# A change to a kernel

A Trainium2 kernel in raw Bass. Each change is traced through the code before it is run; then its result is given, and at the end why.

## The inputs

From the reference program:

~~~python
D_MODEL = 2048
BATCH = 1
SEQ = 256
DEPTH = 1
MEM_LEN = 256
RMS_EPS = 1e-6
DN_HEAD_DIM = 128
DN_WIDTH = D_MODEL // 2
DN_HEADS = DN_WIDTH // DN_HEAD_DIM
DN_CONV = 4
DN_CHUNK = 64
RW_HEAD_DIM = 64
RW_WIDTH = D_MODEL - DN_WIDTH
RW_HEADS = RW_WIDTH // RW_HEAD_DIM
RW_DECAY_LORA = 64
RW_AAA_LORA = 64
RW_GATE_LORA = 128
RW_GN_EPS = 64e-5
DN_COLS = 4 * DN_WIDTH + 2 * DN_HEADS
RW_COLS = 3 * RW_WIDTH + RW_DECAY_LORA + RW_AAA_LORA + RW_GATE_LORA
IN_COLS = DN_COLS + RW_COLS
XA_HEADS = 4
XA_HEAD_DIM = 128
XA_WIDTH = XA_HEADS * XA_HEAD_DIM
FFN_HIDDEN = 4 * D_MODEL
GROUP_WIDTH = 128
HEAD_DIM = 128
D_GMLP = D_MODEL // 4
D_SB = D_MODEL // 4
D_MIX = D_GMLP + D_SB
N_GMLP_GROUPS = D_GMLP // GROUP_WIDTH
N_SB_HEADS = D_SB // HEAD_DIM
N_MIX_GROUPS = D_MIX // GROUP_WIDTH
D_IN = 2 * D_GMLP + 3 * D_SB
SPLIT_POINTS = (D_GMLP, 2 * D_GMLP, 2 * D_GMLP + D_SB, 2 * D_GMLP + 2 * D_SB)
CHUNK = 128
Q_BLOCK = 128
N_GROUPS = 4
EXPERTS_PER_GROUP = 8
TOP_K = 2
def setup_inputs(seed=0):
    out = dict(first_inputs(seed))
    for name, value in second_inputs(seed + 1).items():
        if name != "x":
            out[name + "_2"] = value
    return out
def setup_inputs(seed=0):
    import zlib
    import numpy as np
    out = dict(_drawn_inputs(seed))
    spreads = {}
    factors = {'dn_norm_w': 4.649,
     'rw_w2': 8.0,
     'rw_a2': 3.218,
     'rw_k_k': 5.137,
     'rw_k_a': 4.595,
     'rw_ln_w': 5.496,
     'rw_ln_b': 6.326,
     'xa_norm_w': 8.0,
     'mem_norm_w': 8.0,
     'ffn_norm_w': 2.835,
     'norm1_g_2': 6.053,
     'gm_norm_g_2': 8.0,
     'gm_bs_2': 4.02,
     'q_norm_g_2': 8.0,
     'k_norm_g_2': 8.0,
     'out_norm_g_2': 5.765,
     'norm2_g_2': 4.299,
     'b_group_2': 8.0,
     'b_route_2': 8.0}
    for name, (base, spread) in spreads.items():
        noise = np.random.default_rng([zlib.crc32(name.encode()), seed]).standard_normal(out[name].shape)
        drawn = base * np.exp(spread * noise) if base else spread * noise
        out[name] = jnp.asarray(drawn.astype(out[name].dtype))
    for name, factor in factors.items():
        out[name] = (out[name] * factor).astype(out[name].dtype)
    return out
~~~

## The kernel

This version passes the check below. Parts that the changes do not touch are left out, as marked.

~~~python
from contextlib import ExitStack
import numpy as np
import concourse.bass as bass
from concourse import mybir
F32 = mybir.dt.float32
F32R = mybir.dt.float32r
ALU = mybir.AluOpType
ACT = mybir.ActivationFunctionType
AX = mybir.AxisListType
P = 128
D = 2048
T = 256
TT = T // P
KC = D // P
UNIT_KC = 8
COLS = 512
UNIT = UNIT_KC * COLS
# ... lines 18 to 31 left out
GROUPS, PER_GROUP = 4, 8
EXPERTS = GROUPS * PER_GROUP
ROWS = 32
# ... lines 35 to 40 stand in the diff
STREAM, _at = {}, 0
for _name, _units in (("dn", 16), ("rw", 12), ("lora", 1), ("w_out", 8), ("xk", 2), ("xv", 2), ("xq", 2),
# ... lines 43 to 45 left out
UNITS = _at
# ... lines 47 to 51 left out
    COL[_name] = (_at, _n)
    _at += _n
# ... lines 54 to 60 stand in the diff
CONST, _at = {}, 0
for _name, _n in (("ident", P), ("ones", P), ("tri_le", P), ("tri_gt", P), ("before", TT * T), ("index", PER_GROUP),
# ... lines 63 to 75 left out
        self.rows = 8
class Steps:
    def __init__(self, eng, sem):
        self.eng, self.sem, self.n, self.turn, self.per = eng, sem, 0, None, 0
    def step(self, ins):
        ins.then_inc(self.sem, 1)
        self.n += 1
    def value(self):
        return self.n if self.turn is None else self.turn * self.per + self.n
    def settle(self):
        self.eng.wait_ge(self.sem, self.value())
# ... lines 87 to 93 left out
def load_unit(k, sp, unit, slot):
    src = k.stream[unit] if isinstance(unit, int) else k.stream[bass.ds(unit, 1)].rearrange("a p n -> (a p) n")
    sp.dma_start(k.ring[:, slot].rearrange("p k n -> p (k n)"), src).then_inc(k.loaded[slot], 16)
def col(k, name, n=0):
    at, count = COL[name]
# ... lines 99 to 101 left out
    at, count = COL[name]
    return k.cols[:, at:at + count]
def const(k, name):
    at, n = CONST[name]
    return k.consts[:, at:at + n] if at < N_KEPT else k.mixer_consts[:, at - N_KEPT:at - N_KEPT + n]
def bank(k, b):
    return k.psum[:, b, :]
def features(a):
    return a[:].rearrange("p t n -> p (t n)").rearrange("p (c t) -> p c t", t=T)
def norm_turn(nc, k, src, dst, scale, bias=None, sync=None, await_src=None):
# ... lines 112 to 118 left out
    with nc.Block(no_gpsimd_drain=True) as block:
        if sync is not None:
            @block.sync
            def _(sp):
                sync(sp)
# ... lines 124 to 153 left out
        def _(dve):
# ... lines 155 to 163 left out
            for c in range(TURNED):
                turned = dve.scalar_tensor_tensor(dst[:, c, :], chunk(c), scale(c), factors, ALU.mult, ALU.mult)
# ... lines 166 to 219 left out
        k, at = self.k, self.at
# ... lines 221 to 235 left out
        k, at = self.k, self.at
# ... lines 237 to 246 left out
class SplitRows:
# ... lines 248 to 256 left out
    def weights(self, g, p):
        unit = self.first + 2 * g + 2 * p // UNIT_KC
        row = 2 * p % UNIT_KC
# ... lines 260 to 269 left out
        k, at, n = self.k, self.at, self.PIECES
# ... lines 271 to 286 left out
        k, at, n = self.k, self.at, self.PIECES
# ... lines 288 to 308 left out
def token_group(k, pe, units, lhs, chunks, tile, wait=True):
# ... lines 310 to 314 left out
    for n, (u, row, at_col) in enumerate(units):
# ... lines 316 to 348 left out
    with nc.Block(no_gpsimd_drain=True) as block:
# ... lines 350 to 444 left out
class Modulation:
    RAWS, BANK, COLUMN_SECTIONS, FOLDS = 3, 3, 4, (4, 6, 9, 11)
    def __init__(self, k, io, sums, cols, sb, sem):
        self.k, self.io, self.sums, self.cols = k, io, sums, cols
        self.raw = sb("mod_raw", [P, self.RAWS, D])
# ... lines 450 to 517 left out
        at, n = (8, n) if n < 4 else (0, n - 4) if n < 8 else (16, n - 8)
# ... lines 519 to 647 left out
    first, _ = STREAM["dn"]
    f0 = dn.f0 = k.ft
    with nc.Block(no_gpsimd_drain=True) as block:
        @block.sync
        def _(sp):
            with sp.Fori(0, 3) as i:
                for j in range(4):
                    sp.wait_ge(k.ft_done, i * 8 + f0 + 4 * (j // 2 + 1))
                    load_unit(k, sp, i * 4 + first + SLOTS + j, (first + j) % SLOTS)
            for j in range(12, 16):
                load_next(k, sp, first + j, k.ft_done, f0 + 4 * (j // 2 + 1))
        @block.tensor
        def _(pe):
            dn.gates(pe)
            with pe.Fori(0, 3) as i:
                for m in range(8):
                    tiles.product(pe, m, turn=i)
            for m in range(24, 32):
                tiles.product(pe, m)
                dn.pe_after(pe, m)
# ... lines 668 to 729 left out
    at = qkvz[:, 0:16, :].rearrange("p (a h) t -> p a h t", a=2)
# ... lines 731 to 738 left out
    with nc.Block(no_gpsimd_drain=True) as block:
# ... lines 740 to 803 left out
def deltanet_chain(nc, k, dn, Xs, Us, bufs, out):
# ... lines 805 to 817 left out
    def over(a):
# ... lines 819 to 821 left out
    with nc.Block(no_gpsimd_drain=True) as block:
# ... lines 823 to 871 left out
        def _(dve):
# ... lines 873 to 893 left out
            for g in range(2):
                dve.wait_ge(k.pe_sem, on_pe[f"ks{g}"])
                for h in range(4):
                    row = dn.v_tm[1][:, 4 * g + h, :]
# ... lines 898 to 926 left out
    with nc.Block(no_gpsimd_drain=True) as block:
        @block.tensor
        def _(pe):
            for n, (pieces, _) in enumerate(jobs):
                if n >= 8:
                    pe.wait_ge(k.turn_taken, n0 + n - 7)
                for h, piece in enumerate(pieces):
                    mm = pe.transpose(bank(k, n % 8)[:, h * P:(h + 1) * P], piece, const(k, "ident"))
                mm.then_inc(k.turned, 1)
        @block.scalar
        def _(act):
            for n, (pieces, dst) in enumerate(jobs):
                if n % 2 == 0 or n >= 0:
                    act.wait_ge(k.turned, n0 + n + 1)
                    act.activation(dst, bank(k, n % 8)[:, 0:len(pieces) * P].rearrange("p (h n) -> p h n", n=P),
                                   ACT.Copy).then_inc(k.turn_taken, 1)
    k.turns += len(jobs)
def rwkv_project(nc, k, tiles, u, mix):
    first, _ = STREAM["rw"]
    lora, _ = STREAM["lora"]
    f0 = k.ft
    s = k.dve_steps
    with nc.Block(no_gpsimd_drain=True) as block:
        @block.sync
        def _(sp):
            with sp.Fori(0, 2) as i:
                for j in range(4):
                    sp.wait_ge(k.ft_done, i * 8 + f0 + 4 * (j // 2 + 1))
                    load_unit(k, sp, i * 4 + first + SLOTS + j, (first + j) % SLOTS)
            for j in range(8, 11):
                load_next(k, sp, first + j, k.ft_done, f0 + 4 * (j // 2 + 1))
        @block.tensor
        def _(pe):
            with pe.Fori(0, 3) as i:
                for m in range(8):
                    tiles.product(pe, m, turn=i)
            pe.wait_ge(k.loaded[lora % SLOTS], 16 * (lora // SLOTS + 1))
            w = k.ring[:, lora % SLOTS].rearrange("p k n -> p (k n)").rearrange("p (k n) -> p k n", n=2 * P)
            for m in range(2):
                pe.wait_ge(k.ft_free, f0 + 24 + m + 1)
                for c in range(KC):
                    mm = pe.matmul(bank(k, m)[:, 0:T], w[:, c, m * P:(m + 1) * P], u[:, c, :],
                                   start=(c == 0), stop=(c == KC - 1))
                mm.then_inc(k.ft_done, 1)
        @block.scalar
        def _(act):
            tiles.input_high(act, u)
            with act.Fori(0, 3) as i:
                for m in range(8):
                    tiles.high(act, m, (0, 1), turn=i)
        @block.vector
        def _(dve):
# ... lines 979 to 983 left out
            def shift(ps, less, mu, now, later):
# ... lines 985 to 1032 left out
    with nc.Block(no_gpsimd_drain=True) as block:
# ... lines 1034 to 1165 left out
def rwkv_round(nc, k, t, Xs, Ys, AR, B, K, v_tm, b_tms, k_tms, groups, Rs, Us, ys, tmps, state, gate, out):
# ... lines 1167 to 1175 left out
    def over(a):
# ... lines 1177 to 1180 left out
    with nc.Block(no_gpsimd_drain=True) as block:
        @block.tensor
        def _(pe):
            for n, src in enumerate((B, K)):
                for half in halves:
                    for q in range(2):
                        if n:
                            pe.wait_ge(k.dve_sem, masked0 + 4 * half + 2 * q + 2)
                        for h in range(4 * q, 4 * q + 4):
                            c = 4 * half + h // 2
                            mm = pe.matmul(bank(k, 4 * half + 2 * q + h % 2)[:, (h // 2 % 2) * T:(h // 2 % 2) * T + T],
                                           src[rows(h), c, ts], AR[rows(h), c, t].rearrange("p a n -> p (a n)"),
                                           start=True, stop=True)
                        mm.then_inc(k.rw_quad, 1)
# ... lines 1195 to 1221 left out
    with nc.Block(no_gpsimd_drain=True) as block:
# ... lines 1223 to 1327 left out
    with nc.Block(no_gpsimd_drain=True) as block:
        @block.sync
        def _(sp):
            with sp.Fori(0, 2) as i:
                for j in range(4):
                    sp.wait_ge(k.tt_done, i * 4 + t0 + 2 * (j // 2 + 1))
                    load_unit(k, sp, i * 4 + first + SLOTS + j, (first + j) % SLOTS)
        @block.tensor
        def _(pe):
            with pe.Fori(0, 2) as i:
                for g in range(2):
                    rows.group(pe, g, turn=i)
        @block.scalar
        def _(act):
            rows.input_high(act, mixed)
            with act.Fori(0, 2) as i:
                for g in range(2):
                    rows.high(act, g, range(8), turn=i)
# ... lines 1346 to 1361 left out
def cross_attention(nc, k, x, scope_sb, mem, h_t, mem_t, mem_in):
# ... lines 1363 to 1376 left out
    spare = bank(k, 4 + (t0 + 2) % 4)
# ... lines 1378 to 1381 left out
    with nc.Block(no_gpsimd_drain=True) as block:
        @block.sync
        def _(sp):
            for part, sem, value in (("xk", k.ft_done, f0 + 4), ("xv", k.tt_done, t0 + 2), ("xq", k.ft_done, f0 + 8)):
                for j in range(2):
                    load_next(k, sp, STREAM[part][0] + j, sem, value)
            for j in range(2):
                load_next(k, sp, STREAM["xo"][0] + j, k.tt_done, o0 + 8)
# ... lines 1390 to 1523 left out
        def _(dve):
# ... lines 1525 to 1544 left out
            for c in range(KC):
                if c % 2 == 0:
                    dve.wait_ge(k.turned, turns + c // 2 + 1)
                row = dve.scalar_tensor_tensor(h_t[:, c, :], turned(c), col(k, "xa_norm", c), factors, ALU.mult, ALU.mult)
# ... lines 1549 to 1571 left out
class TwoLayers:
# ... lines 1573 to 1579 left out
        self.raw = sb(name + "_raw", [P, raws, HALF])
# ... lines 1581 to 1588 left out
    def at(self, e, per, c=0):
# ... lines 1590 to 1595 left out
    def load(self, sp, e, j):
        number, slot = self.number(e, j), self.slots(j)[0]
# ... lines 1598 to 1614 left out
def load_weights(two, sp, beside=None):
    def step(e, halves):
        for j in halves:
            sp.wait_ge(two.lo_done, two.at(e, two.per, j - two.downs - two.raws + 1))
            two.load(sp, e, j)
            if beside is not None:
                beside(e, j)
# ... lines 1622 to 1624 left out
def high_part(two, k, act, t0, e, j):
    raw, part = two.slots(j)
    per, downs, before = two.per, two.downs, j - two.parts
# ... lines 1628 to 1642 left out
def low_part(two, dve, e, j):
    raw, part = two.slots(j)
# ... lines 1645 to 1648 left out
    f0, t0, at = k.ft, k.tt, two.at
# ... lines 1650 to 1691 left out
class Ffn:
    RAWS, HIGHS, LOWS = 4, 3, 3
# ... lines 1694 to 1696 left out
        self.raw = sb("ffn_raw", [P, self.RAWS, HALF])
# ... lines 1698 to 1718 left out
    def load(self, sp, number):
        slot = number % self.RAWS
# ... lines 1721 to 1746 left out
    with nc.Block(no_gpsimd_drain=True) as block:
        @block.scalar
        def _(act):
            act.activation(u_hi[:], u[:], ACT.Copy).then_inc(k.act_sem, 1)
            act.activation(mod.c_silu[:], cols_of(k, "c"), ACT.Silu)
        @block.vector
        def _(dve):
            dve.wait_ge(k.act_sem, k.act_n + 1)
            dve.tensor_tensor(u_lo[:], u[:], u_hi[:].bitcast(F32), ALU.subtract)
    k.act_n += 1
    order = f.order()
    with nc.Block(no_gpsimd_drain=True) as block:
        @block.sync
        def _(sp):
            for i in range(mod.RAWS):
                mod.load(sp, i)
            for number in range(f.RAWS, len(order)):
                sp.wait_ge(f.low, number - f.RAWS + 1)
                f.load(sp, number)
                mod.loads_with(sp, number)
# ... lines 1767 to 1854 left out
    with nc.Block(no_gpsimd_drain=True) as block:
        @block.sync
        def _(sp):
            sp.dma_start(weight[:], io["final_norm"]).then_inc(k.small_in, 16)
        @block.tensor
        def _(pe):
            for n in range(8):
                pe.matmul(bank(k, n), const(k, "ones"), gates[:, n // 4, n % 4 * COLS:(n % 4 + 1) * COLS], start=True,
                          stop=True).then_inc(k.mod_rows, 1)
        @block.scalar
        def _(act):
            for t in range(TT):
                act.activation(squares, x[:, t, :], ACT.Square, accum_out=k.ssq[:, t:t + 1]).then_inc(k.act_sem, 1)
                act.wait_ge(k.act_sem, k.act_n + t + 1)
            act.activation(k.rms[:], k.ssq[:], ACT.Sqrt, bias=k.eps[:, 0:1], scale=1.0 / D).then_inc(k.act_sem, 1)
            for n in range(8):
                act.wait_ge(k.mod_rows, n + 1)
                act.activation(gates[:, n // 4, n % 4 * COLS:(n % 4 + 1) * COLS], bank(k, n), ACT.Copy)
# ... lines 1873 to 1887 left out
def second_mixer(nc, k, io, x, h_t, gate, scope_sb, sem, make_router):
    s = k.dve_steps
    first, _ = STREAM["w_in_2"]
# ... lines 1891 to 1895 left out
    rows = SplitRows(k, first, lambda n, shape, dtype: split.enter_context(nc.sbuf_tensor(n, shape, dtype)), "in_2")
    spare = h_t[:].rearrange("p c t -> p (c t)")
    squares = spare[:, 0:3 * TT * COLS].rearrange("p (t n) -> p t n", t=TT)
    proj_summed, proj_root = sem("proj_summed"), sem("proj_root")
    with nc.Block(no_gpsimd_drain=True) as block:
        @block.sync
        def _(sp):
            sp.dma_start(ws[:], io["gm_ws"]).then_inc(k.small_in, 16)
            sp.dma_start(gm_norm[:], io["gm_norm"]).then_inc(k.small_in, 16)
            for j in range(10):
                load_next(k, sp, first + j, k.tt_done, t0 + 2 * (j // 2 + 1))
        @block.tensor
        def _(pe):
            for g in range(5):
                rows.group(pe, g)
# ... lines 1911 to 1960 left out
    router = make_router()
# ... lines 1962 to 1966 left out
    before, out_norm = const(k, "before"), cols_of(k, "out_norm")
# ... lines 1968 to 1976 left out
    with nc.Block(no_gpsimd_drain=True) as block:
        @block.sync
        def _(sp):
            router.load(sp, io)
# ... lines 1981 to 2067 left out
        def _(dve):
# ... lines 2069 to 2124 left out
            for t in range(TT):
                dve.tensor_tensor(y[:, t, 4:8], bank(k, t).rearrange("p (g n) -> p g n", n=P),
                                  y_ssq[:, t, 4:8].unsqueeze(2).broadcast_to([P, 4, P]), ALU.mult).then_inc(y_scaled, 1)
# ... lines 2128 to 2134 left out
    with nc.Block(no_gpsimd_drain=True) as block:
        @block.sync
        def _(sp):
            for j in range(4):
                load_next(k, sp, first + j, k.tt_done, t0 + 2 * (j + 1))
        @block.tensor
        def _(pe):
            for n in range(4):
                token_group(k, pe, unit_rows(first + n, MIX_GROUPS), y_t, range(MIX_GROUPS), t0 + 2 * n)
        @block.vector
        def _(dve):
            s.eng = dve
            for n in range(8):
                dve.wait_ge(k.tt_done, t0 + n + 1)
                own = slice((n // 2) * COLS, (n // 2 + 1) * COLS)
                dve.tensor_tensor(gated[:, n % 4, :], bank(k, 4 + (t0 + n) % 4), gate[:, own], ALU.mult)\
                   .then_inc(k.tt_free, 1)
                dve.wait_ge(k.tt_free, 4 + t0 + n + 1)
                s.step(dve.tensor_tensor(x[:, n % 2, own], x[:, n % 2, own], gated[:, n % 4, :], ALU.add))
            s.settle()
    k.tt += 8
    return router
class Router:
    ROWS = 64
    LANDED = 144
    def __init__(self, k, sb, scale, shift):
        self.k, self.scale, self.shift = k, scale, shift
        self.sorting = Sorting(sb)
        self.w, self.b = sb("w_route", [P, KC, 36]), sb("b_route", [1, 36])
        self.w_norm, self.offsets = sb("w_route_norm", [P, KC, self.ROWS]), sb("route_offsets", [P, 36])
        self.pick = sb("route_pick", [P, 36])
    def load(self, sp, io):
        sp.dma_start(self.w[:], io["w_route"]).then_inc(self.k.small_in, 16)
        sp.dma_start(self.b[:], io["b_route"]).then_inc(self.k.small_in, 16)
        sp.dma_start(self.sorting.const[:], io["sorting"]).then_inc(self.k.small_in, 16)
    def offset(self, pe, ps):
        pe.wait_ge(self.k.small_in, self.LANDED)
# ... lines 2172 to 2174 left out
    def prepare(self, dve, ps):
        dve.wait_ge(self.k.small_in, self.LANDED)
# ... lines 2177 to 2182 left out
class Sorting:
    ORDER = [n for i in range(MOE_SPARE) for n in (2 * i, EXPERTS + i, 2 * i + 1)]
    def __init__(self, sb):
# ... lines 2186 to 2192 stand in the diff
        return self.const[:, at:at + n]
def route(nc, k, x, x_t, xn_hi, router, scope_sb, first_loads):
    s, sorting = k.dve_steps, router.sorting
# ... lines 2196 to 2205 left out
    both, any_of = scope_sb("both", [P, TT, 2, EXPERTS]), scope_sb("any_of", [P, TT, EXPERTS])
    over, tiles = scope_sb("over", [P, 7]), scope_sb("tiles", [P, 1])
    wide = scope_sb("tiles_wide", [P, P])
    passed, at = scope_sb("passed", [P, EXPERTS]), scope_sb("expert_at", [P, 1])
    tables = scope_sb("tables", [P, TT, 3, EXPERTS])
    found, of_row = scope_sb("found", [P, TT, 2, 3, EXPERTS]), scope_sb("of_row", [P, TT, 2, 3])
# ... lines 2212 to 2217 left out
    with nc.Block(no_gpsimd_drain=True) as block:
        @block.sync
        def _(sp):
            first_loads(sp)
# ... lines 2222 to 2239 left out
        def _(act):
            for t in range(TT):
                act.activation(squares[:], x[:, t, :], ACT.Square, accum_out=k.ssq[:, t:t + 1]).then_inc(k.act_sem, 1)
                act.wait_ge(k.act_sem, on_act[f"square{t}"])
            act.activation(k.rms[:, 0:TT], k.ssq[:, 0:TT], ACT.Sqrt, bias=k.eps[:, 0:1], scale=1.0 / D).then_inc(k.act_sem, 1)
            act.wait_ge(k.dve_sem, on_dve["rstd"])
            for t in range(TT):
                act.activation(xn_hi[:, t, :], x[:, t, :], ACT.Copy, scale=k.rstd[:, t:t + 1])
# ... lines 2248 to 2276 left out
    with nc.Block(no_gpsimd_drain=True) as block:
        @block.vector
        def _(dve):
# ... lines 2280 to 2299 left out
            dve.tensor_tensor(w1[:], v[1][:], v[0][:], ALU.subtract).then_inc(k.moe_chosen, 1)
# ... lines 2301 to 2309 left out
            s.step(dve.tensor_tensor(over[rows], bank(k, 2)[rows, 0:7], sorting.of("steps")[rows], ALU.is_gt))
# ... lines 2311 to 2314 left out
            ranks = bank(k, 3)[:, 0:TT * EXPERTS].rearrange("p (t e) -> p t e", t=TT)
# ... lines 2316 to 2322 left out
                s.step(dve.scalar_tensor_tensor(tables[:, t, 2, :], before[:, 0:EXPERTS], float(ROWS), sorting.of("jump"),
                                                ALU.mult, ALU.add))
# ... lines 2325 to 2337 left out
            s.step(dve.scalar_tensor_tensor(sorting.slot[:], of_row[:, :, :, 0], -1.0, of_row[:, :, :, 1], ALU.add, ALU.add))
# ... lines 2339 to 2345 stand in the diff
            s.settle()
            s.step(dve.reciprocal(sorting.weight[:, :, 0], p_group[:]))
# ... lines 2348 to 2364 left out
        def _(act):
            act.wait_ge(k.moe_chosen, 1)
            act.activation(w1[:], w1[:], ACT.Exp).then_inc(k.act_sem, 1)
            for t in range(TT):
                act.activation(e4[:, t, :], e4[:, t, :], ACT.Exp, accum_out=total[:, t:t + 1]).then_inc(k.act_sem, 1)
    k.act_n += 3
class Experts:
    UNITS, STAGED = 3, 8
    def __init__(self, k, weights, sb, sem):
        self.k, self.weights = k, weights
        self.raw = sb("moe_raw", [P, 2, self.UNITS, UNIT])
        self.unit_in = [[sem(f"moe_unit_in{slot}_{u}") for u in range(self.UNITS)] for slot in range(2)]
        self.spare_in = [sem(f"moe_spare_in{u}") for u in range(self.UNITS)]
        self.used_up, self.used_down, self.parts = sem("moe_used_up"), sem("moe_used_down"), sem("moe_parts")
# ... lines 2379 to 2391 stand in the diff
    def landed(self, n, u):
        return (self.spare_in[u] if n % 3 == 1 else self.unit_in[self.slot(n)][u]), 16 * (n // 3 + 1)
    def load(self, sp, n, u):
        slot = self.slot(n)
        sp.dma_start(self.raw[:, slot, u], self.weights[self.UNITS * Sorting.ORDER[n] + u]).then_inc(self.unit_in[slot][u], 16)
    def load_spare(self, pool, n, u, at, filled):
        src = self.weights[bass.ds(at + u, 1)].rearrange("a p n -> (a p) n")
        pool.dma_start(self.raw[:, 0, u], src, cond=filled).then_inc(self.spare_in[u], 16)
    def free(self, eng, n, u):
        if u < 2:
            eng.wait_ge(self.used_up, 2 * n + u + 1)
        else:
            eng.wait_ge(self.used_down, n + 1)
    def first_loads(self, sp):
# ... lines 2406 to 2413 stand in the diff
    def folds(tile):
        return bank(k, 2 + tile % 2)[:, 0:4 * ROWS].rearrange("p (a c n) -> p a c n", a=2, c=2)
    def outs(tile):
        return bank(k, 4 + tile % 2)
    def gathers(piece):
# ... lines 2419 to 2432 stand in the diff
                at = pool.value_load(sorting.spare_of[i:i + 1, 0:1], min_val=0, max_val=e.UNITS * (EXPERTS - 1))
                filled = pool.value_load(sorting.filled[i:i + 1, 0:1], min_val=0, max_val=1)
# ... lines 2435 to 2440 stand in the diff
                quad, g = piece // 4, piece % 4
# ... lines 2442 to 2455 left out
            def up(tile, u):
                pe.wait_ge(*e.landed(tile, u))
                w = e.raw[:, e.slot(tile), u]
                for c in range(UNIT_KC):
                    q = c % 4
                    mm = pe.matmul(summed(tile)[strip(q), :], e.x_t[:, tile // 4 % 2, UNIT_KC * u + c, strip(tile % 4)],
                                   w[:, c * COLS:(c + 1) * COLS], start=u == 0 and c < 4, stop=u == 1 and c >= 4)
                mm.then_inc(e.used_up, 1)
            def fold(tile):
                pe.wait_ge(e.parts, tile + 1)
                if tile >= 2:
                    pe.wait_ge(e.hid_done, tile - 1)
                for a in range(2):
                    for c in range(2):
# ... lines 2470 to 2473 left out
            def down(tile):
                pe.wait_ge(e.hid_done, tile + 1)
                pe.wait_ge(*e.landed(tile, 2))
                if tile >= 2:
                    pe.wait_ge(e.y_done, tile - 1)
                w = e.raw[:, e.slot(tile), 2]
                for c in range(2):
                    for q in range(4):
# ... lines 2482 to 2487 stand in the diff
                shared_next, shared = tile % 3 == 0, tile % 3 == 1
# ... lines 2489 to 2501 left out
                if shared_next:
                    if tile:
                        down(tile - 1)
                    if tile + 4 < MOE_TILES:
                        gather(tile + 4, range(2))
# ... lines 2507 to 2512 stand in the diff
                        gather(tile + 4)
# ... lines 2514 to 2518 left out
        def _(act):
            def spread(piece):
# ... lines 2521 to 2524 left out
                for c in range(4):
                    n = 4 * g + c
                    act.activation(e.x_t[:, quad % 2, n, :], gathers(piece)[:, c, :], ACT.Identity, scale=scale(n),
                                   bias=shift(n)).then_inc(e.x_act, 1)
# ... lines 2529 to 2533 left out
            def part(tile):
                act.wait_ge(e.used_up, 2 * tile + 2)
# ... lines 2536 to 2547 stand in the diff
                if tile and tile % 3 != 1:
                    silu(tile - 1)
                part(tile)
                if tile % 3 == 0:
# ... lines 2552 to 2562 stand in the diff
            def places(quad):
                if quad >= 2:
# ... lines 2565 to 2569 left out
                for t in range(TT):
                    rows = e.place[:, quad % 2, t, :]
                    ins = dve.scalar_tensor_tensor(rows, own, sorting.slot[:, t, 1:2], rows.bitcast(F32), ALU.is_equal, ALU.add)
                    if t == 0:
                        s.step(ins)
                ins.then_inc(e.staged, 1)
            def low(g):
                own = slice(g * COLS, (g + 1) * COLS)
                for t in range(TT):
                    ins = dve.scalar_tensor_tensor(xn_lo[:, t, own], x[:, t, own], k.rstd[:, t:t + 1],
                                                   xn_hi[:, t, own].bitcast(F32), ALU.mult, ALU.subtract)
                ins.then_inc(e.x_low, 1)
# ... lines 2582 to 2593 left out
                    dve.wait_ge(e.used_down, tile - 1)
                dve.tensor_tensor(e.hid[:, tile % 2], e.silu[:, tile % 2], folds(tile)[:, 1], ALU.mult).then_inc(e.hid_done, 1)
# ... lines 2596 to 2609 stand in the diff
                if tile % 3 == 0:
# ... lines 2611 to 2616 stand in the diff
                    places(tile // 4 + 2)
                if tile % 3 == 0:
                    take(tile)
                elif tile % 3 == 2:
# ... lines 2621 to 2655 stand in the diff
        def sb(name, shape, scope=ctx, dtype=F32, side=None):
            return scope.enter_context(nc.sbuf_tensor(name, shape, dtype, side=side))
        def kept(name, shape, dtype=F32):
            return sb(name, shape, dtype=dtype, side="right")
        def sem(name):
            return ctx.enter_context(nc.semaphore(name))
# ... lines 2662 to 2666 left out
            sem("turned"), sem("turn_taken"), sem("gates_ready"), sem("inv_masked")
        k.inv_first, k.inv_second, k.inv_taken, k.dve_sem = \
# ... lines 2669 to 2676 stand in the diff
        k.mod_rows = sem("mod_rows")
# ... lines 2678 to 2696 left out
        k.dve_steps = Steps(None, k.dve_sem)
        k.psum = ctx.enter_context(nc.psum_tensor("psum", [P, 8, 512], F32))
# ... lines 2699 to 2707 left out
        def begin(sp, w_gate):
            for t in range(TT):
                sp.dma_start(x[:, t, :], io["x"][t * P:(t + 1) * P, :]).then_inc(k.x_in[t], 16)
            sp.dma_start(k.consts[:], io["consts"][:, 0:N_KEPT]).then_inc(k.consts_in, 16)
            sp.dma_start(k.cols[:], io["cols"]).then_inc(k.consts_in, 16)
            sp.dma_start(w_gate[:], io["w_gate"]).then_inc(k.small_in, 16)
            for u in range(SLOTS):
                load_unit(k, sp, u, u)
                if u == 0:
                    sp.dma_start(k.mixer_consts[:], io["consts"][:, N_KEPT:]).then_inc(k.small_in, 16)
            sp.wait_ge(k.consts_in, 32)
        with nc.Block(no_gpsimd_drain=True) as block:
            @block.vector
            def _(dve):
                dve.memset(k.eps[:], EPS)
                dve.memset(k.one[:], 1.0)
            @block.tensor
            def _(pe):
                pe.sem_inc(k.ft_free, 8)
                pe.sem_inc(k.ft_done, 4)
                pe.sem_inc(k.piece_used, 1)
                pe.sem_inc(k.tt_free, 8)
                pe.sem_inc(k.tt_done, 4)
                pe.sem_inc(k.row_used, 8)
# ... lines 2732 to 2734 left out
        with ExitStack() as mixer:
# ... lines 2736 to 2755 left out
            with ExitStack() as rw:
# ... lines 2757 to 2772 left out
                    def _(sp):
                        sp.dma_start(lora, io["lora"]).then_inc(k.small_in, 16)
                    @block.vector
                    def _(dve):
                        dve.memset(k.gn_eps[:], RW_GN_EPS)
                        dve.memset(state[:], 0.0)
# ... lines 2779 to 2805 left out
                with nc.Block(no_gpsimd_drain=True) as block:
                    @block.sync
                    def _(sp):
                        for unit in range(STREAM["w_out"][0] + 2, STREAM["w_out"][0] + SLOTS):
                            load_unit(k, sp, unit, unit % SLOTS)
                        for t in range(TT):
                            sp.dma_start(mem[:, t, :], io["mem"][t * P:(t + 1) * P, :]).then_inc(k.mem_in[t], 16)
# ... lines 2813 to 2820 left out
        mod_cols, scale1, scale2 = kept("mod_cols", [P, 64]), kept("scale1", [P, 16]), kept("scale2", [P, 16])
        ring.close()
        shared = sb("shared", [P, TT, D], gates)
        with ExitStack() as ffn:
            def ffn_sb(name, shape, dtype=F32):
                return sb(name, shape, ffn, dtype)
            f = Ffn(k, io["ffn"], ffn_sb, sem)
# ... lines 2828 to 2830 left out
            mod = Modulation(k, io, shared, mod_cols, ffn_sb, sem)
# ... lines 2832 to 2839 left out
        with ExitStack() as second:
            h_t = sb("h_t", [P, KC, T], second)
            norm_turn(nc, k, x, h_t, lambda c: scale1[:, c:c + 1], lambda c: mod_cols[:, c:c + 1], sync=refill)
            with ExitStack() as mixer:
                router = second_mixer(nc, k, io, x, h_t, shared[:, 0, :], lambda n, shape: sb(n, shape, mixer), sem,
                                      lambda: Router(k, kept, scale2[:], lambda c: mod_cols[:, 32 + c:33 + c]))
        ring.close()
        gate_rows = kept("gate_rows", [P, COLS])
        with nc.Block(no_gpsimd_drain=True) as block:
            @block.vector
            def _(dve):
                for strip in range(4):
                    own = slice(ROWS * strip, ROWS * strip + ROWS)
                    dve.tensor_copy(gate_rows[own], shared[own, 1, strip * COLS:(strip + 1) * COLS])
# ... lines 2854 to 2865 stand in the diff
        w = w.reshape(-1, UNIT_KC, P, w.shape[1] // COLS, COLS)
# ... lines 2867 to 2920 left out
    moe = np.concatenate([moe_up, moe_down], 1).reshape(-1, P, UNIT)
    experts, order = np.arange(EXPERTS), np.array(Sorting.ORDER)
    sorting = {
        "slot": np.broadcast_to((ROWS * order[:, None] + np.arange(ROWS)).reshape(-1), (P, MOE_SLOTS)),
# ... lines 2925 to 2931 stand in the diff
                     a["ffn_w2"][0].reshape(FFN_BLOCKS, COLS, D))
# ... lines 2933 to 2946 left out
def kernel(**inputs):
# ... lines 2948 to 2951 left out
    arrays = {n: np.ascontiguousarray(v) for n, v in arrays.items()}
# ... lines 2953 to 2959 stand in the diff
~~~

## The check

Each version is built for the chip and then run in the instruction-level simulator with its race detector on. The run must end, and the outputs must be finite and agree with the reference within bounds. A version can fail by a data race, a semaphore race, a deadlock, NaN or inf, wrong values, a read of memory that it has not written, or a refusal by the build. The simulator fills memory that was never written with NaN and refuses most reads of bytes that still belong to an earlier tile.

## Change 1, to the kernel above

~~~diff
--- before.py
+++ after.py
@@ -35,6 +35,7 @@
 MOE_TILES = EXPERTS + (2 * T - EXPERTS) // ROWS + 1
 MOE_SLOTS = MOE_TILES * ROWS
 MOE_SPARE = MOE_TILES - EXPERTS
+NO_ROW = 8 * T
 D_EXPERT = 256
 MOD_COLS = 6 * D
 MOD_ORDER = (0, 1, 3, 4, 2, 5)
@@ -54,7 +55,7 @@
 N_COLS = _at
 MOE, _at = {}, 0
 for _name, _n in (("slot", MOE_SLOTS), ("fold", ROWS), ("steps", 7), ("start", EXPERTS),
-                  ("jump", EXPERTS), ("earlier", EXPERTS + 1), ("tile", 1)):
+                  ("jump", EXPERTS), ("earlier", EXPERTS + 1), ("tile", 1), ("quarter", 1)):
     MOE[_name] = (_at, _n)
     _at += _n
 N_MOE = _at
@@ -2186,7 +2187,7 @@
         self.const = sb("sorting", [P, N_MOE])
         self.slot = sb("slot_of", [P, TT, 2])
         self.weight = sb("weight_of", [P, TT, 2])
-        self.row = sb("row_of", [P, TT, 2], dtype=mybir.dt.int32)
+        self.rank = sb("rank_of", [P, TT, 2])
         self.spare_of, self.filled = (sb(n, [P, 1], dtype=mybir.dt.int32) for n in ("spare_of", "spare_filled"))
     def of(self, name):
         at, n = MOE[name]
@@ -2339,7 +2340,7 @@
             s.settle()
             s.step(dve.tensor_tensor(sorting.slot[:], sorting.slot[:], beyond[:], ALU.add))
             s.settle()
-            s.step(dve.tensor_copy(sorting.row[:], sorting.slot[:]))
+            s.step(dve.tensor_copy(sorting.rank[:], of_row[:, :, :, 0]))
             dve.wait_ge(k.act_sem, k.act_n + 3)
             s.step(dve.scalar_tensor_tensor(p_group[:], w1[:].rearrange("p t a -> p (t a)"), 1.0, total[:],
                                             ALU.add, ALU.mult))
@@ -2379,13 +2380,15 @@
         self.folded, self.silu_done, self.hid_done = sem("moe_folded"), sem("moe_silu_done"), sem("moe_hid_done")
         self.gathered, self.x_act, self.x_dve = sem("moe_gathered"), sem("moe_x_act"), sem("moe_x_dve")
         self.staged, self.y_done, self.x_low = sem("moe_staged"), sem("moe_y_done"), sem("moe_x_low")
-        self.row_in = [sem(f"moe_row_in{n}") for n in range(2 * TT)]
-        self.stored = [sem(f"moe_stored{n}") for n in range(self.STAGED)]
+        self.hot_done, self.hot_mm, self.rows_known = sem("moe_hot_done"), sem("moe_hot_mm"), sem("moe_rows_known")
+        self.scattered = sem("moe_scattered")
     def buffers(self, sb):
         self.place = sb("moe_place", [P, 2, TT, P], dtype=F32R)
         self.x_t = sb("moe_x_t", [P, 2, KC, P])
         self.part, self.silu = sb("moe_part", [P, 2, COLS]), sb("moe_silu", [P, 2, 2, ROWS])
         self.hid, self.stage = sb("moe_hid", [P, 2, 2, ROWS]), sb("moe_stage", [P, self.STAGED, COLS])
+        self.row_weight, self.row_at = sb("moe_row_weight", [P, MOE_TILES]), sb("moe_row_at", [P, MOE_TILES], dtype=mybir.dt.int32)
+        self.hot_row = sb("moe_hot_row", [P, TT, 2, P])
     @staticmethod
     def slot(n):
         return n % 3 // 2
@@ -2406,8 +2409,14 @@
         for n in (0, 2):
             for u in range(self.UNITS):
                 self.load(sp, n, u)
-def experts(nc, k, io, e, x, xn_hi, xn_lo, sorting, scale, shift, gate_rows):
-    s = k.dve_steps
+def experts(nc, k, io, e, x, xn_hi, xn_lo, router, scale, shift, gate_rows):
+    s, sorting = k.dve_steps, router.sorting
+    spare = router.w_norm[:].rearrange("p c n -> p (c n)")
+    hot_tile = spare[:, 0:8 * MOE_TILES].rearrange("p (t c v n) -> p t c v n", t=TT, c=2, v=2)
+    over = spare[:, 512:540].rearrange("p (t c n) -> p t c n", t=TT, c=2)
+    earlier, row, first_row = (spare[:, 544 + 4 * n:548 + 4 * n].rearrange("p (t c) -> p t c", t=TT) for n in range(3))
+    token = spare[:, 556:558]
+    out_rows = io["out"].rearrange("t (q n) -> (t q) n", n=COLS)
     quads = MOE_TILES // 4
     def summed(tile):
         return bank(k, tile % 2)
@@ -2419,14 +2428,24 @@
         return bank(k, 6 + piece % 2).rearrange("p (c n) -> p c n", c=4)
     def strip(n):
         return slice(ROWS * n, ROWS * n + ROWS)
+    def scatter(pool, tile):
+        pool.wait_ge(e.y_done, tile + 1)
+        if tile:
+            pool.wait_ge(e.scattered, 16 * tile)
+        pool.indirect_dma_start(out_rows, bass.IndirectOffsetOnAxis(ap=e.row_at[:, tile:tile + 1], axis=0),
+                                e.stage[:, tile % e.STAGED], None, bounds_check=4 * T - 1, oob_is_err=False,
+                                compute_op=ALU.add).then_inc(e.scattered, 16)
     with nc.Block(no_gpsimd_drain=True) as block:
         @block.sync
         def _(sp):
+            for t in range(TT):
+                sp.dma_start(io["out"][t * P:(t + 1) * P, :], x[:, t, :]).then_inc(k.out_written, 16)
             for n in range(3, MOE_TILES):
                 if n % 3 != 1:
                     for u in range(e.UNITS):
                         e.free(sp, n - 2 if n % 3 == 0 else n - 3, u)
                         e.load(sp, n, u)
+            sp.wait_ge(e.scattered, 16 * MOE_TILES)
         @block.gpsimd
         def _(pool):
             for i in range(MOE_SPARE):
@@ -2435,6 +2454,12 @@
                 for u in range(e.UNITS):
                     e.free(pool, 3 * i, u)
                     e.load_spare(pool, 3 * i + 1, u, at, filled)
+                if i == 0:
+                    pool.wait_ge(k.out_written, 16 * TT)
+                    pool.wait_ge(e.rows_known, 1)
+                for tile in range(max(3 * i - 1, 0), 3 * i + 2):
+                    scatter(pool, tile)
+            scatter(pool, MOE_TILES - 1)
         @block.tensor
         def _(pe):
             def gather(piece, chunks=range(4)):
@@ -2482,6 +2507,12 @@
                         mm = pe.matmul(outs(tile)[strip(q), :], e.hid[:, tile % 2, c, :],
                                        w[:, c * D + q * COLS:c * D + (q + 1) * COLS], start=c == 0, stop=c == 1)
                 mm.then_inc(e.used_down, 1)
+            def row_tables():
+                pe.wait_ge(e.hot_done, 1)
+                for n in range(2 * TT):
+                    mm = pe.matmul(bank(k, 3)[:, 256:256 + 2 * MOE_TILES], e.hot_row[:, n // 2, n % 2, :],
+                                   hot_tile[:, n // 2, n % 2].rearrange("p v n -> p (v n)"), start=n == 0, stop=n == 2 * TT - 1)
+                mm.then_inc(e.hot_mm, 1)
             for g in range(3):
                 gather(g)
             for tile in range(MOE_TILES):
@@ -2507,6 +2538,8 @@
                     fold(tile)
                     if tile + 4 < MOE_TILES:
                         gather(tile + 4, range(2, 4))
+                    if tile == 0:
+                        row_tables()
                     down(tile)
                 else:
                     if tile + 4 < MOE_TILES:
@@ -2536,12 +2569,6 @@
                 if tile >= 2:
                     act.wait_ge(e.folded, tile - 1)
                 act.activation(e.part[:, tile % 2], summed(tile), ACT.Copy).then_inc(e.parts, 1)
-            def store(tile):
-                act.wait_ge(e.y_done, tile + 1)
-                at = ROWS * Sorting.ORDER[tile]
-                for q in range(4):
-                    act.dma_start(io["rows"][at:at + ROWS, q * COLS:(q + 1) * COLS], e.stage[strip(q), tile % e.STAGED])\
-                       .then_inc(e.stored[tile % e.STAGED], 16)
             for g in (0, 2):
                 spread(g)
             for tile in range(MOE_TILES):
@@ -2552,11 +2579,7 @@
                     silu(tile)
                 if tile % 2 == 0 and tile + 4 < MOE_TILES:
                     spread(tile + 4)
-                if tile >= 2:
-                    store(tile - 2)
             silu(MOE_TILES - 1)
-            store(MOE_TILES - 2)
-            store(MOE_TILES - 1)
         @block.vector
         def _(dve):
             s.eng = dve
@@ -2596,14 +2619,47 @@
             def take(tile):
                 dve.wait_ge(e.used_down, tile + 1)
                 if tile >= e.STAGED:
-                    dve.wait_ge(e.stored[tile % e.STAGED], 64 * (tile // e.STAGED))
-                dve.tensor_tensor(e.stage[:, tile % e.STAGED], outs(tile), gate_rows[:], ALU.mult).then_inc(e.y_done, 1)
+                    dve.wait_ge(e.scattered, 16 * (tile - e.STAGED + 1))
+                dve.scalar_tensor_tensor(e.stage[:, tile % e.STAGED], outs(tile), e.row_weight[:, tile:tile + 1], gate_rows[:],
+                                         ALU.mult, ALU.mult).then_inc(e.y_done, 1)
+            def hots():
+                steps, ranks = sorting.of("steps"), sorting.rank[:]
+                starts = sorting.of("slot").rearrange("p (n r) -> p n r", r=ROWS)
+                for t in range(TT):
+                    s.step(dve.tensor_scalar(token[:, t:t + 1], sorting.of("tile"), 4.0, float(4 * P * t - NO_ROW), ALU.mult, ALU.add))
+                s.step(dve.tensor_tensor(over, ranks.unsqueeze(3).broadcast_to([P, TT, 2, 7]),
+                                         steps.unsqueeze(1).unsqueeze(1).broadcast_to([P, TT, 2, 7]), ALU.is_gt))
+                s.settle()
+                s.step(dve.tensor_reduce(earlier, over, AX.X, ALU.add))
+                s.settle()
+                s.step(dve.scalar_tensor_tensor(row, earlier, -float(ROWS), ranks, ALU.mult, ALU.add))
+                s.settle()
+                s.step(dve.tensor_scalar(row, row, -1.0, None, ALU.add))
+                s.settle()
+                s.step(dve.tensor_tensor(first_row, sorting.slot[:], row, ALU.subtract))
+                s.settle()
+                for t in range(TT):
+                    for c in range(2):
+                        dve.tensor_scalar(e.hot_row[:, t, c, :].rearrange("p (q r) -> p q r", r=ROWS),
+                                          starts[:, 0:1, :].broadcast_to([P, 4, ROWS]), row[:, t, c:c + 1], None, ALU.is_equal)
+                        dve.tensor_scalar(hot_tile[:, t, c, 0, :], starts[:, :, 0], first_row[:, t, c:c + 1],
+                                          sorting.weight[:, t, c:c + 1], ALU.is_equal, ALU.mult)
+                        ins = dve.tensor_scalar(hot_tile[:, t, c, 1, :], starts[:, :, 0], first_row[:, t, c:c + 1],
+                                                token[:, t:t + 1], ALU.is_equal, ALU.mult)
+                ins.then_inc(e.hot_done, 1)
+            def row_tables():
+                dve.wait_ge(e.hot_mm, 1)
+                s.step(dve.tensor_copy(e.row_weight[:], bank(k, 3)[:, 256:256 + MOE_TILES]))
+                dve.tensor_scalar(e.row_at[:], bank(k, 3)[:, 256 + MOE_TILES:256 + 2 * MOE_TILES], sorting.of("quarter"), None,
+                                  ALU.add).then_inc(e.rows_known, 1)
+                s.settle()
             places(0)
             for g in range(4):
                 low(g)
             spread(1)
             places(1)
             spread(3)
+            hots()
             for tile in range(MOE_TILES):
                 if tile and tile % 3 != 1:
                     hidden(tile - 1)
@@ -2611,6 +2667,8 @@
                     if tile:
                         take(tile - 1)
                     hidden(tile)
+                    if tile == 0:
+                        row_tables()
                 if tile % 2 and tile + 4 < MOE_TILES:
                     spread(tile + 4)
                 if tile % 4 == 0 and tile // 4 + 2 < quads:
@@ -2621,35 +2679,6 @@
                     take(tile - 1)
             hidden(MOE_TILES - 1)
             take(MOE_TILES - 1)
-    rows = [[e.raw[:, 0, c, t * D:(t + 1) * D] for c in range(2)] for t in range(TT)]
-    with nc.Block(no_gpsimd_drain=True) as block:
-        @block.gpsimd
-        def _(pool):
-            for n in range(e.STAGED):
-                pool.wait_ge(e.stored[n], 64 * len(range(n, MOE_TILES, e.STAGED)))
-            for t in range(TT):
-                for c in range(2):
-                    pool.indirect_dma_start(rows[t][c], None, io["rows"],
-                                            bass.IndirectOffsetOnAxis(ap=sorting.row[:, t, c:c + 1], axis=0))\
-                        .then_inc(e.row_in[2 * t + c], 16)
-        @block.vector
-        def _(dve):
-            s.eng = dve
-            for t in range(TT):
-                for c in range(2):
-                    dve.wait_ge(e.row_in[2 * t + c], 16)
-                    ins = dve.scalar_tensor_tensor(x[:, t, :], rows[t][c], sorting.weight[:, t, c:c + 1], x[:, t, :],
-                                                   ALU.mult, ALU.add)
-                    if c == 0:
-                        s.step(ins)
-                        s.settle()
-                ins.then_inc(k.out_ready, 1)
-        @block.sync
-        def _(sp):
-            for t in range(TT):
-                sp.wait_ge(k.out_ready, t + 1)
-                sp.dma_start(io["out"][t * P:(t + 1) * P, :], x[:, t, :]).then_inc(k.out_written, 16)
-            sp.wait_ge(k.out_written, 16 * TT)
 def program(nc, io):
     k = Kit(io["stream"])
     with ExitStack() as ctx:
@@ -2669,8 +2698,7 @@
             sem("inv_first"), sem("inv_second"), sem("inv_taken"), sem("dve_sem")
         k.act_sem, k.pe_sem, k.consts_in = \
             sem("act_sem"), sem("pe_sem"), sem("consts_in")
-        k.out_ready, k.out_written, k.small_in = \
-            sem("out_ready"), sem("out_written"), sem("small_in")
+        k.out_written, k.small_in = sem("out_written"), sem("small_in")
         k.row_high, k.row_low, k.row_used = sem("row_high"), sem("row_low"), sem("row_used")
         k.moe_chosen, k.moe_counted, k.moe_tiles = \
             sem("moe_chosen"), sem("moe_counted"), sem("moe_tiles")
@@ -2854,12 +2882,11 @@
         gates.close()
         moe = Experts(k, io["moe"], sb, sem)
         xn_hi, xn_lo = (sb(n, [P, TT, D], dtype=F32R) for n in ("xn_hi", "xn_lo"))
-        sorting = router.sorting
         with ExitStack() as routing:
             x_t = sb("x_turned", [P, KC, T], routing)
             route(nc, k, x, x_t, xn_hi, router, lambda n, shape: sb(n, shape, routing), moe.first_loads)
         moe.buffers(sb)
-        experts(nc, k, io, moe, x, xn_hi, xn_lo, sorting, lambda c: scale2[:, c:c + 1],
+        experts(nc, k, io, moe, x, xn_hi, xn_lo, router, lambda c: scale2[:, c:c + 1],
                 lambda c: mod_cols[:, 32 + c:33 + c], gate_rows)
 def lay_out(a):
     def units(w, order):
@@ -2925,7 +2952,7 @@
         "fold": m % ROWS == np.arange(ROWS), "steps": np.broadcast_to(ROWS * np.arange(1, 8), (P, 7)),
         "start": np.broadcast_to(ROWS * experts, (P, EXPERTS)),
         "jump": np.broadcast_to(ROWS * (EXPERTS - 1 - experts), (P, EXPERTS)),
-        "earlier": m < np.arange(EXPERTS + 1), "tile": m,
+        "earlier": m < np.arange(EXPERTS + 1), "tile": m, "quarter": m // ROWS + NO_ROW,
     }
     sorting = np.concatenate([np.asarray(sorting[n], np.float32) for n in MOE], 1)
     ffn = two_layers(a["ffn_w1"][0].reshape(D, FFN_BLOCKS, COLS).transpose(1, 0, 2),
@@ -2953,7 +2980,6 @@
     io = {n: nc.dram_tensor("in_" + n, v.shape, mybir.dt.from_np(v.dtype), kind="ExternalInput").ap()
           for n, v in arrays.items()}
     io["out"] = nc.dram_tensor("out", (T, D), F32, kind="ExternalOutput").ap()
-    io["rows"] = nc.dram_tensor("expert_rows", (MOE_SLOTS, D), F32).ap()
     program(nc, io)
     got = run_bass_kernel_spmd(nc, [{"in_" + n: v for n, v in arrays.items()}], core_ids=[0])
     return got.results[0]["out"].reshape(1, T, D)
~~~

### Trace

1. Hunks in order.
- Constants: `NO_ROW = 8 * T` = 2048; MOE gains a `quarter` column.
- Sorting: `row` (int32) becomes `rank` (fp32, same size). Route copies `of_row[..., 0]` into it in place of the int cast.
- Experts: `row_in` and `stored` (12 semaphores) go; `hot_done`, `hot_mm`, `rows_known`, `scattered` come. New buffers are `row_weight`, `row_at`, `hot_row`.
- `experts`: views over `router.w_norm`. Pool gains `scatter`, sync writes `x` to `out` first, PE gains `row_tables` (bank 3, columns 256:352), ACT loses `store`. DVE's `take` gains a row weight, and `hots` and `row_tables` are new. The final block is removed.
- `out_ready` and `io["rows"]` go; `quarter` is `m // ROWS + NO_ROW`.

2. Sizes. MOE_TILES = 32 + 480//32 + 1 = 48 and MOE_SPARE = 16. `w_norm` holds 16*64 = 1024 floats. `hot_tile` takes 0:384 (2*2*2*48), `over` 512:540 (2*2*7), the three small views 544:556, `token` 556:558. They are disjoint and inside the tile. The PSUM output is 96 columns from 256, ending at 352, inside one bank. SBUF growth is 2048 + 192 + 192 bytes; the total cannot be formed because N_KEPT and N_COLS are not printed.

3. Are the row numbers right? `of_row[...,0]` is a rank from 1, since slot is computed as rank - 1 + start. Rank 1: earlier 0, row 0. Rank 32: `32 > 32` is false, row 31. Rank 33: earlier 1, row 0. Rank 256: seven steps, row 256-224-1 = 31. No expert exceeds 256 tokens. `first_row = slot - row` is a multiple of 32: for rank 33 the printed tables give 32*before + 32*(31-e), which with start 32e and rank-1 yields 32*(32+before). `starts[:, n, 0]` is 32*ORDER[n], so equality picks processing tile n. All values are exact in fp32.

4. Is the destination index right? For partition m = 32q + r, `hot_row` is one where row equals r, because `starts[:, 0:1, :]` is 0..31 (ORDER[0] = 0), repeated over four q. The product sums a single `4p + 512t - 2048`; adding `quarter` gives 4*token + q. `out_rows` row (t q) has stride 512, so it matches the stage strips. An empty row becomes 2048 + q, above `bounds_check=4 * T - 1` = 1023, with `oob_is_err=False`. Weight there is 0, and `take` writes every stage row anyway.

5. Does a scatter repeat an index? One tile belongs to one expert, a token picks an expert once, and the four strips differ in q. The Trainium skill's DMA page warns that duplicate indices in one DMA lose additions; none occur here among the indices within `bounds_check`. The same page warns about accumulating DMAs overlapping other accesses. `pool.wait_ge(e.scattered, 16 * tile)` waits for each earlier full count, and `pool.wait_ge(k.out_written, 16 * TT)` covers the two plain writes of `x`.

6. Pool coverage. i=0 scatters 0, 1; i=1 scatters 2, 3, 4; i=15 scatters 44, 45, 46; the tail scatters 47. All 48 appear, and sync waits for 768. Can it deadlock? `scatter(1)` needs `take(1)`, run at DVE tile 2, needing down(1) and the spare load of tile 1, issued before it. Load 7 follows `scatter(4)`, which needs no spare load past load 4. `take(8)` waits `scattered` 16, tile 0's scatter. The chain runs forward.

7. New handshake at tile 0. DVE `hots()` ends before its loop and increments `hot_done`; the PE waits for it after fold(0). PE increments `hot_mm` before down(0). DVE runs hidden(0), then waits for `hot_mm`. fold(0) needs ACT's part(0), and hidden(0) needs silu(0); neither printed function waits for a table. No cycle shows.

8. Same-engine DVE reads: `token` and `over` are settled before use, and so are earlier, row, in-place row and first_row. The last `hots` instruction carries `hot_done` behind its in-order predecessors. `row_weight` is stepped and settled before `take(0)`, which follows at the `tile % 3 == 0` branch. `row_at` completes before `rows_known` reaches 1, which pool awaits once before scatter 0.

9. Reused memory. `w_norm` belongs to `router`, allocated through `kept`; its projection is over before the experts block. `sorting.rank` is written in route, before the same block's later settle. Removed waits: `stored` guarded the stage slots and now `scattered` does: take(8) reuses slot 0 after 16, take(47) after 16*40, that is scatters 0 to 39, including slot 7's last user 39. The old final `out_written` wait is subsumed by the pool's.

10. Operand legality: fp32 matmuls with 128 rows and N=96; DVE reads one PSUM tensor per instruction; scalar pointers share fp32; the accumulating indirect DMA is on GpSimd, where the skill places it. Pool touches no PSUM.

11. Bank 3. Does anything still use it near the table? `folds(1)` is bank 3, columns 0:128. fold(0) is in bank 2. `row_tables` runs one complete start/stop group, so fold(1)'s later start cannot damage its data: clearing bits leaves data, as the PSUM page states. Is DVE's read of 256:352 ordered before fold(1)? fold(1) waits `parts` >= 2 and has no `hid_done` wait below tile 2. down(0) needs `hid_done` 1, given before DVE's row_tables. So no printed semaphore orders them by bank; lines 2489 to 2501 are left out.

12. How close are they in time? When `hot_mm` fires, DVE has two 48-column instructions. The PE must finish down(0) (8 matmuls of 512 columns, itself after hidden(0)), then tile 1's spare weights, whose unit 0 and 1 land before up(1)'s 16 matmuls, then ACT's part(1). That is microseconds later than DVE's reads. The bytes are disjoint, so no value can be hit; a purely order-based bank check would object, a timed one would not.

13. Does an all-skipped scatter still count? Each carries `.then_inc(e.scattered, 16)` as a normal completion; an empty tile's stage is finite since old weights remain in the slot.

14. Weighing: arithmetic, scatter order, stage reuse and liveness all close. The riskiest new access is the repeated accumulate into `out`, closed by `pool.wait_ge(e.scattered, 16 * tile)`. The residual doubts are the bank 3 pair of step 11 and the unformed space total. The likely forecast is a pass.

Verdict before the run: it passes the check (chance of passing: 69 in 100).

### Result

The version failed with a data race.

~~~text
PsumBankConflict: PSUM bank conflict (core 0): PE WRITE(psum) and the earlier DVE READ(psum) both use PSUM bank 3, partitions 0-31, and nothing orders them: the earlier instruction is DVE instruction #1374 and engine PE is only synchronized with DVE instructions through #1372.
Prior Instruction I-20853 : DVE TensorScalarPtr out=[dt.int32@moe_row_at_set:[[48, 128], [1, 48]]] in=[dt.float32@psum_set+1840:[[4096, 128], [1, 48]], dt.float32@sorting_set+1673:[[1674, 128], [1, 1]]] op0=AluOpType.add reverse0=False op1=AluOpType.bypass reverse1=False apply_transpose=False is_tensor_scalar_addr=False is_scalar_tensor_tensor=False is_tensor_tensor_scan=False negate_second_output=False  update:S[moe_rows_known]++1
Current Instruction I-17963 :  PE Matmult wait:S[moe_parts]>=2 out=[dt.float32@psum_set+1536:[[4096, 128], [1, 32]]] in=[dt.float32@sorting_set+1536:[[1674, 128], [1, 32]], dt.float32@moe_part_set+512:[[1024, 128], [1, 128]]] start_tensor_calc=True stop_tensor_calc=True tile_size=(128, 128) tile_position=(0, 0) 
~~~

## Trying a fix

Step 11 found this. The earlier DVE instruction #1374, which reads `psum_set+1840` into `moe_row_at_set`, raises only `rows_known`; the PE write at `psum_set+1536` is `fold(1)`, waiting `moe_parts` >= 2. `fold(1)` must also await `rows_known`, since later folds follow it.

~~~diff
--- before.py
+++ after.py
@@ -2489,4 +2489,6 @@
             def fold(tile):
                 pe.wait_ge(e.parts, tile + 1)
+                if tile == 1:
+                    pe.wait_ge(e.rows_known, 1)
                 if tile >= 2:
                     pe.wait_ge(e.hid_done, tile - 1)
~~~

`rows_known` is raised by the last DVE read of bank 3, and the copy before it is an in-order predecessor, so both reads precede `fold(1)`. DVE needs only `hot_mm`, which PE raises before `down(0)`, so the wait closes no cycle. `rows_known` has a single increment, so PE and pool can both await it. No buffer is added. The remaining risk is the scatter path, which the first fault may have kept from running in full. Chance of passing: 82 in 100.

The patched version passed the check.

The run confirms that `fold(1)` lacked an order after the table reads, and the check met no further fault; the patched version was not run on a chip. The try calls the read that raises `rows_known` the last DVE read of bank 3. It is the last one before `fold(1)`: `hidden(1)` and the later odd tiles read bank 3 again through `folds(tile)`, and `hid_done` orders those reads against the later folds. The patch cures the fault: PE now waits for the last of the two reads. It gives up the freedom of PE's `fold(1)` to start before they end and keeps the whole change. The same wait could stand on PE before `down(0)`, where it would hold back `down(0)` as well.

## Why change 1 failed

The rule is the message's: two engines on one bank and partitions 0-31 need an order, though the columns differ. The Trainium skill's PSUM page says the same for bank × quadrant.

In the passing kernel DVE made no such table read of bank 3 here, and later reuse was held by `hid_done`.

On a chip, disjoint columns still collide if simultaneous. Here `down(0)`'s 8 matmuls of 512 columns lie between `hid_done` 1 and `fold(1)`, against two 48-column reads. An actual overlap looks unlikely but nothing forbids it (not run).

The trace in hindsight. Step 11 reached the exact pair and its missing order: "no printed semaphore orders them by bank". Step 12 then dismissed it by estimated time: "microseconds later than DVE's reads". A conflict defined as two accesses that nothing orders is not closed by duration. Whether the detector goes by order or by time was left open and then assumed in the kernel's favour.

Step 12's "The bytes are disjoint, so no value can be hit" is also false. The PSUM page measured collisions at disjoint columns of one bank and quadrant, with wrong data read. Step 14 demoted the finding to a "residual doubt" and forecast a pass.

Step 2's growth leaves out the 4 bytes per partition of the `quarter` column, which have no part in the failure. The other counts recounted hold: 48 tiles, 96 columns ending at 352, and `take(47)` waiting for 640.

To carry over. When a change parks a new result in unused columns of a PSUM bank, find every other engine's nearest accesses to that bank and quadrant, before and after, reads as well as writes, and name what orders each of them against the write and the reads of the new result. Neither disjoint columns nor a wide time margin is an order.
